# Reworking the routing stretch between the second norm and the expert loop: order on ScalarE, PSUM logits, the u2 split, PE seeds

A Trainium2 kernel in raw Bass, reviewed for correctness before it was run.

## The reference

~~~python
import math
import jax, jax.numpy as jnp
from jax import lax
import numpy as np
D_MODEL = 1024
BATCH = 1
SEQ = 256
DEPTH = 1
POOL_WINDOWS = (2, 4, 8, 16)
POOL_WIDTH = D_MODEL // 2
POOL_GROUP = POOL_WIDTH // len(POOL_WINDOWS)
HEAD_DIM = 64
ATTN_GROUPS = ((128, 1), (512, 4), (2048, 16))
HEADS_PER_GROUP = 4
N_HEADS = HEADS_PER_GROUP * len(ATTN_GROUPS)
ATTN_WIDTH = N_HEADS * HEAD_DIM
ATTN_OUT_WIDTH = HEADS_PER_GROUP * HEAD_DIM
ATTN_BLOCK = 128
ROT_DIM = HEAD_DIM // 4
ROPE_THETA = 500000.0
N_BRANCHES = 2
IN_WIDTH = POOL_WIDTH + 3 * ATTN_WIDTH + N_BRANCHES * D_MODEL
N_EXPERTS = 32
TOP_K = 4
D_EXPERT = D_MODEL
SWIGLU_ALPHA = 1.702
SWIGLU_LIMIT = 7.0
MOE_BLOCK = 256
DN_ALPHA = (2.0 * DEPTH) ** 0.25
DN_BETA = (8.0 * DEPTH) ** -0.25
LN_EPS = 1e-5
NEG_INF = -1e30
kernel_name = "hybrid_pool_dilated_attn_moe_deepnorm_adaln"
def layer_norm(x, g=None, b=None):
    xf = x.astype(jnp.float32)
    mu = jnp.mean(xf, axis=-1, keepdims=True)
    var = jnp.mean(jnp.square(xf - mu), axis=-1, keepdims=True)
    y = (xf - mu) * lax.rsqrt(var + LN_EPS)
    if g is not None:
        y = y * g.astype(jnp.float32) + b.astype(jnp.float32)
    return y.astype(x.dtype)
def pool_mixer(xp, pool_w, pool_scale):
    B, S, _ = xp.shape
    G = len(POOL_WINDOWS)
    xf = xp.reshape(B, S, G, POOL_GROUP).astype(jnp.float32)
    cs = jnp.cumsum(xf, axis=1)
    cs0 = jnp.concatenate([jnp.zeros_like(cs[:, :1]), cs], axis=1)
    t = jnp.arange(S)
    means = []
    for g, w in enumerate(POOL_WINDOWS):
        c_g = cs0[:, :, g]
        lo = jnp.concatenate([jnp.zeros((B, w - 1, POOL_GROUP), jnp.float32),
                              c_g[:, :S - w + 1]], axis=1)
        cnt = jnp.minimum(t + 1, w).astype(jnp.float32)[None, :, None]
        means.append((c_g[:, 1:] - lo) / cnt)
    mixed = (jnp.stack(means, axis=2) - xf).astype(xp.dtype)
    y = jnp.einsum('bsgc,gcd->bsgd', mixed, pool_w).reshape(B, S, POOL_WIDTH)
    return y * pool_scale
def partial_rotary(x, positions):
    half = ROT_DIM // 2
    inv_freq = jnp.power(ROPE_THETA, -jnp.arange(half, dtype=jnp.float32) * (2.0 / ROT_DIM))
    ang = positions.astype(jnp.float32)[..., None] * inv_freq
    cos = jnp.cos(ang)[:, :, None, :]
    sin = jnp.sin(ang)[:, :, None, :]
    xf = x.astype(jnp.float32)
    x1, x2 = xf[..., :half], xf[..., half:ROT_DIM]
    out = jnp.concatenate([x1 * cos - x2 * sin, x2 * cos + x1 * sin, xf[..., ROT_DIM:]], axis=-1)
    return out.astype(x.dtype)
def dilated_window_attention(q, k, v, window, dilation):
    B, S, H, E = q.shape
    n_back = window // dilation
    L = S // dilation
    nb = -(-L // ATTN_BLOCK)
    Lp = nb * ATTN_BLOCK
    def to_blocks(a):
        a = a.reshape(B, L, dilation, H, E).transpose(0, 2, 1, 3, 4)
        a = jnp.pad(a, ((0, 0), (0, 0), (0, Lp - L), (0, 0), (0, 0)))
        return a.reshape(B, dilation, nb, ATTN_BLOCK, H, E)
    def with_prev(a):
        prev = jnp.pad(a[:, :, :-1], ((0, 0), (0, 0), (1, 0), (0, 0), (0, 0), (0, 0)))
        return jnp.concatenate([prev, a], axis=3)
    qb = to_blocks(q)
    kk = with_prev(to_blocks(k))
    vv = with_prev(to_blocks(v))
    s = jnp.einsum('bdnqhe,bdnkhe->bdnhqk', qb, kk,
                   preferred_element_type=jnp.float32) * (E ** -0.5)
    qi = jnp.arange(ATTN_BLOCK)[:, None]
    kj = jnp.arange(2 * ATTN_BLOCK)[None, :]
    dist = ATTN_BLOCK + qi - kj
    band = (dist >= 0) & (dist <= n_back)
    has_prev = (jnp.arange(nb)[:, None, None] > 0) | (kj[None] >= ATTN_BLOCK)
    mask = band[None] & has_prev
    s = jnp.where(mask[None, None, :, None], s, NEG_INF)
    m = jnp.max(s, axis=-1, keepdims=True)
    p = jnp.exp(s - m)
    den = jnp.sum(p, axis=-1, keepdims=True)
    o = jnp.einsum('bdnhqk,bdnkhe->bdnqhe', p.astype(v.dtype), vv,
                   preferred_element_type=jnp.float32)
    o = o / jnp.swapaxes(den, 3, 4)
    lse = jnp.swapaxes((m + jnp.log(den))[..., 0], 3, 4)
    o = o.reshape(B, dilation, Lp, H, E)[:, :, :L].transpose(0, 2, 1, 3, 4).reshape(B, S, H, E)
    lse = lse.reshape(B, dilation, Lp, H)[:, :, :L].transpose(0, 2, 1, 3).reshape(B, S, H)
    return o, lse
def clamped_swiglu_expert(xb, wg, bg, wu, bu, wd, bd):
    g = xb @ wg + bg
    up = xb @ wu + bu
    g = jnp.minimum(g, SWIGLU_LIMIT)
    up = jnp.clip(up, -SWIGLU_LIMIT, SWIGLU_LIMIT)
    h = g * jax.nn.sigmoid(SWIGLU_ALPHA * g) * (up + 1.0)
    return h @ wd + bd
def moe_ffn(u, w_router, b_router, w_gate, b_gate, w_up, b_up, w_down, b_down):
    B, S, D = u.shape
    N = B * S
    A = N * TOP_K
    xt = u.reshape(N, D)
    logits = (xt @ w_router).astype(jnp.float32) + b_router.astype(jnp.float32)
    top_val, top_idx = lax.top_k(logits, TOP_K)
    probs = jax.nn.softmax(top_val, axis=-1)
    eid = top_idx.reshape(A).astype(jnp.int32)
    tid = jnp.arange(A, dtype=jnp.int32) // TOP_K
    wgt = probs.reshape(A)
    order = jnp.argsort(eid)
    se = eid[order]
    counts = jax.ops.segment_sum(jnp.ones((A,), jnp.int32), eid, num_segments=N_EXPERTS)
    offsets = jnp.cumsum(counts) - counts
    padded = (counts + MOE_BLOCK - 1) // MOE_BLOCK * MOE_BLOCK
    pad_ends = jnp.cumsum(padded)
    pad_offsets = pad_ends - padded
    dest = pad_offsets[se] + jnp.arange(A, dtype=jnp.int32) - offsets[se]
    nblk = -(-A // MOE_BLOCK) + N_EXPERTS
    P = nblk * MOE_BLOCK
    row_tok = jnp.full((P,), N, jnp.int32).at[dest].set(tid[order])
    row_w = jnp.zeros((P,), jnp.float32).at[dest].set(wgt[order])
    blk_exp = jnp.minimum(jnp.searchsorted(pad_ends, jnp.arange(nblk) * MOE_BLOCK, side='right'),
                          N_EXPERTS - 1).astype(jnp.int32)
    xpad = jnp.concatenate([xt, jnp.zeros((1, D), xt.dtype)], axis=0)
    xs = xpad[row_tok].reshape(nblk, MOE_BLOCK, D)
    def expert_block(args):
        xb, e = args
        return clamped_swiglu_expert(xb, w_gate[e], b_gate[e], w_up[e], b_up[e], w_down[e], b_down[e])
    ys = lax.map(expert_block, (xs, blk_exp)).reshape(P, D)
    out = jax.ops.segment_sum(ys.astype(jnp.float32) * row_w[:, None], row_tok,
                              num_segments=N + 1)[:N]
    return out.astype(u.dtype).reshape(B, S, D)
def setup_inputs(seed: int = 0) -> dict:
    key = jax.random.key(seed)
    ks = jax.random.split(key, 26)
    nrm = lambda k, shape, s: jax.random.normal(k, shape, jnp.float32) * s
    Dd, L = D_MODEL, DEPTH
    G = len(POOL_WINDOWS)
    x = jax.random.normal(ks[0], (BATCH, SEQ, Dd), jnp.float32)
    c = jax.random.normal(ks[1], (BATCH, Dd), jnp.float32)
    offs = jax.random.randint(ks[2], (BATCH, 1), 0, 4096, jnp.int32)
    positions = (jnp.arange(SEQ, dtype=jnp.int32)[None, :] + offs).astype(jnp.int32)
    return {
        "x": x,
        "c": c,
        "positions": positions,
        "w_ada": nrm(ks[3], (L, Dd, 6 * Dd), 0.1 * Dd ** -0.5),
        "b_ada": nrm(ks[4], (L, 6 * Dd), 0.01),
        "w_in": nrm(ks[5], (L, Dd, IN_WIDTH), Dd ** -0.5),
        "pool_w": nrm(ks[6], (L, G, POOL_GROUP, POOL_GROUP), POOL_GROUP ** -0.5),
        "pool_scale": 1.0 + nrm(ks[7], (L, POOL_WIDTH), 0.1),
        "w_pool_out": nrm(ks[8], (L, POOL_WIDTH, Dd), POOL_WIDTH ** -0.5),
        "w_attn_out": nrm(ks[9], (L, ATTN_OUT_WIDTH, Dd), ATTN_OUT_WIDTH ** -0.5),
        "w_o": nrm(ks[10], (L, Dd, Dd), DN_BETA * Dd ** -0.5),
        "ln1_g": 1.0 + nrm(ks[11], (L, Dd), 0.02),
        "ln1_b": nrm(ks[12], (L, Dd), 0.02),
        "w_router": nrm(ks[13], (L, Dd, N_EXPERTS), Dd ** -0.5),
        "b_router": nrm(ks[14], (L, N_EXPERTS), 0.01),
        "w_gate": nrm(ks[15], (L, N_EXPERTS, Dd, D_EXPERT), Dd ** -0.5),
        "b_gate": nrm(ks[16], (L, N_EXPERTS, D_EXPERT), 0.01),
        "w_up": nrm(ks[17], (L, N_EXPERTS, Dd, D_EXPERT), Dd ** -0.5),
        "b_up": nrm(ks[18], (L, N_EXPERTS, D_EXPERT), 0.01),
        "w_down": nrm(ks[19], (L, N_EXPERTS, D_EXPERT, Dd), DN_BETA * D_EXPERT ** -0.5),
        "b_down": nrm(ks[20], (L, N_EXPERTS, Dd), 0.01),
        "ln2_g": 1.0 + nrm(ks[21], (L, Dd), 0.02),
        "ln2_b": nrm(ks[22], (L, Dd), 0.02),
    }
def reference(x, c, positions, w_ada, b_ada, w_in, pool_w, pool_scale, w_pool_out, w_attn_out,
              w_o, ln1_g, ln1_b, w_router, b_router, w_gate, b_gate, w_up, b_up, w_down, b_down,
              ln2_g, ln2_b):
    B, S, D = x.shape
    splits = [POOL_WIDTH, POOL_WIDTH + ATTN_WIDTH, POOL_WIDTH + 2 * ATTN_WIDTH,
              POOL_WIDTH + 3 * ATTN_WIDTH, POOL_WIDTH + 3 * ATTN_WIDTH + D_MODEL]
    for l in range(DEPTH):
        ada = jax.nn.silu(c) @ w_ada[l] + b_ada[l]
        shift1, scale1, gate1, shift2, scale2, gate2 = jnp.split(ada[:, None, :], 6, axis=-1)
        u = layer_norm(x) * (1.0 + scale1) + shift1
        proj = u @ w_in[l]
        xp, q, k, v, g_p, g_a = jnp.split(proj, splits, axis=-1)
        pool_y = pool_mixer(xp, pool_w[l], pool_scale[l])
        q = partial_rotary(q.reshape(B, S, N_HEADS, HEAD_DIM), positions)
        k = partial_rotary(k.reshape(B, S, N_HEADS, HEAD_DIM), positions)
        v = v.reshape(B, S, N_HEADS, HEAD_DIM)
        outs, lses = [], []
        for gi, (window, dilation) in enumerate(ATTN_GROUPS):
            hs = slice(gi * HEADS_PER_GROUP, (gi + 1) * HEADS_PER_GROUP)
            o, lse = dilated_window_attention(q[:, :, hs], k[:, :, hs], v[:, :, hs], window, dilation)
            outs.append(o)
            lses.append(lse)
        mix_w = jax.nn.softmax(jnp.stack(lses, axis=0), axis=0)
        attn = jnp.sum(mix_w[..., None] * jnp.stack(outs, axis=0), axis=0)
        attn = attn.reshape(B, S, ATTN_OUT_WIDTH).astype(x.dtype)
        merged = (jax.nn.sigmoid(g_p) * (pool_y @ w_pool_out[l])
                  + jax.nn.sigmoid(g_a) * (attn @ w_attn_out[l]))
        mix = merged @ w_o[l]
        x = layer_norm(DN_ALPHA * x + (1.0 + gate1) * mix, ln1_g[l], ln1_b[l])
        u2 = layer_norm(x) * (1.0 + scale2) + shift2
        ffn = moe_ffn(u2, w_router[l], b_router[l], w_gate[l], b_gate[l], w_up[l], b_up[l],
                      w_down[l], b_down[l])
        x = layer_norm(DN_ALPHA * x + (1.0 + gate2) * ffn, ln2_g[l], ln2_b[l])
    return x
_drawn_inputs = setup_inputs
def setup_inputs(seed=0):
    import zlib
    import numpy as np
    out = dict(_drawn_inputs(seed))
    spreads = {}
    factors = {'b_router': 3.385,
     'b_gate': 22.614,
     'b_up': 33.017,
     'b_down': 8.0,
     'ln2_g': 7.593,
     'ln2_b': 7.795}
    for name, (base, spread) in spreads.items():
        noise = np.random.default_rng([zlib.crc32(name.encode()), seed]).standard_normal(out[name].shape)
        drawn = base * np.exp(spread * noise) if base else spread * noise
        out[name] = __import__('jax').numpy.asarray(drawn.astype(out[name].dtype))
    for name, factor in factors.items():
        out[name] = (out[name] * factor).astype(out[name].dtype)
    return out
~~~

## The kernel before

This version passed the check below.

Parts that the change does not touch are left out, as marked.

~~~python
import math
from contextlib import ExitStack
import numpy as np
import concourse.bass as bass
from concourse import mybir
F32 = mybir.dt.float32
BF16 = mybir.dt.bfloat16
I32 = mybir.dt.int32
U32 = mybir.dt.uint32
ALU = mybir.AluOpType
ACT = mybir.ActivationFunctionType
AX = mybir.AxisListType
P = 128
D = 1024
S = 256
NT = S // P
KT = D // P
HALF = 512
POOL_WIDTH = D // 2
POOL_WINDOWS = (2, 4, 8, 16)
PG = len(POOL_WINDOWS)
HEAD_DIM = 64
GROUPS = ((128, 1), (512, 4), (2048, 16))
NG = len(GROUPS)
HEAD_SLOTS = 4
ATTN_WIDTH = NG * HEAD_SLOTS * HEAD_DIM
QT = ATTN_WIDTH // P
ROT_DIM = HEAD_DIM // 4
ROPE_THETA = 500000.0
NE = 32
TOP_K = 4
CAP = 64
CHUNKS = S // CAP - 1
SWIGLU_ALPHA = 1.702
SWIGLU_LIMIT = 7.0
DN_ALPHA = 2.0 ** 0.25
LN_EPS = 1e-5
NEG_INF = -1e30
SLOT = 4096
SLOTS = 8
FRONT_SLOTS = 6
UNITS = 6
BODY = 4
TURNS = NE // BODY
DVE_KT = 6
FRONT = [("ada", 0), ("ada", 1), ("ada", 2), ("ada", 3), ("in", 1), ("in", 2), ("in", 3), ("ada", 4),
# ... lines 47 to 49 left out
IN_COLS = [(0, 512), (512, 1024), (1024, 1536), (1536, 2048), (2048, 2560), (2560, 2816)] + \
          [(2816 + 512 * j, 3328 + 512 * j) for j in range(4)]
SLOT_OF = {u: n % FRONT_SLOTS for n, u in enumerate(FRONT)}
TURN_OF = {u: n // FRONT_SLOTS + 1 for n, u in enumerate(FRONT)}
FILLS = [sum(n % FRONT_SLOTS == s for n in range(len(FRONT))) if s < FRONT_SLOTS else 0 for s in range(SLOTS)]
RING = [6, 7, 2, 3, 4, 5, 0, 1]
C_IDENT, C_PERM, C_TRI = 0, 128, 256
C_RANKS, C_EXPERTS, C_PICK, C_RCNT = 384, 448, 480, 512
C_FREQ, C_EPS, C_DROP1, C_DROP2, C_ONE = 576, 577, 578, 579, 580
N_CONST = 581
PADDED = NE + 2
TWO_PI_PARTS = []
# ... lines 62 to 66 left out
ROUND = 1.5 * 2.0 ** 23
# ... lines 68 to 98 left out
def layer_kernel(nc, x, c, positions, w_ada, b_ada, w_in, pool_w, pool_scale, w_pool_out, w_attn_out, w_o,
# ... lines 100 to 102 left out
    with ctx:
        def sb(name, shape, dt=F32):
            return ctx.enter_context(nc.sbuf_tensor(name, shape, dt))
        def sem(name):
            return ctx.enter_context(nc.semaphore(name))
# ... lines 108 to 120 left out
        small = sb("small", [P, 104])
        def view(t, start, size, dt=F32, parts=P):
            a = t[0:parts, start:start + size]
            return a if dt is F32 else a.bitcast(dt)
# ... lines 125 to 136 left out
        xn = ln_tok[:, :].rearrange("p (t n) -> p t n", t=NT)
        u2 = xn
        u_t = feat_region[:, :].rearrange("p (k t) -> p k t", k=KT)
        xp_t = view(pool_region, 0, PG * S).rearrange("p (g t) -> p g t", g=PG)
# ... lines 141 to 143 left out
        pool_tmp = gates[:, 12:16, :]
        bias_raw = view(gate_region, 0, 2 * D, parts=96).rearrange("p (m n) -> p m n", m=2)
        attn_t = view(attn_region, 0, 2 * S).rearrange("p (j t) -> p j t", j=2)
        ada_acc = acc_region[:, :].rearrange("p (b n) -> p b n", b=2)
        ada_rows = row_region[:, :].rearrange("p (r n) -> p r n", r=4)
        pool_w_sb = view(row_region, 3584, PG * P).rearrange("p (g d) -> p g d", g=PG)
        b_ada_raw = view(feat_region, 0, HALF, parts=96)
        c_col, c_silu, c_sig = small[:, 0:8], small[:, 8:16], small[:, 16:24]
        shift1, scale1 = small[:, 24:32], small[:, 32:40]
        stats = small[:, 40:64].rearrange("p (t h s) -> p t h s", t=NT, h=2)
        moments = small[:, 64:68].rearrange("p (t s) -> p t s", t=NT)
        std, rstd = small[:, 68:70], small[:, 70:72]
        row_max, row_sum, row_inv = small[:, 72:74], small[:, 74:76], small[:, 76:78]
        pool_scale_c = small[:, 78:82]
        most_f, most_all = small[:, 82:83], small[:, 83:84]
        most_i = small[:, 84:85].bitcast(I32)
        one_bf = small[:, 85:86].bitcast(BF16)
        pick_rows = small[:, 86:102].bitcast(BF16)
        logits = view(attn_region, 0, 64).rearrange("p (t e) -> p t e", t=NT)
        top_v = view(attn_region, 64, 16).rearrange("p (t k) -> p t k", t=NT)
        top_i = view(attn_region, 80, 16, U32).rearrange("p (t k) -> p t k", t=NT)
        top_f = view(attn_region, 96, 16).rearrange("p (t k) -> p t k", t=NT)
        top_e = view(attn_region, 112, 8).rearrange("p (t k) -> p t k", t=NT)
        top_n, top_s, top_r = (view(attn_region, 120 + 2 * k, 2) for k in range(3))
        terms = view(attn_region, 128, NT * TOP_K * NE).rearrange("p (t k e) -> p t k e", t=NT, k=TOP_K)
        weight = view(attn_region, 384, NT * PADDED).rearrange("p (t e) -> p t e", t=NT)
        rank1 = view(attn_region, 452, NT * PADDED).rearrange("p (t e) -> p t e", t=NT)
        chosen = view(attn_region, 520, 32, BF16).rearrange("p (t e) -> p t e", t=NT)
        b_router_sb = router_w[0:1, KT, :]
        tri_bf = view(attn_region, 584, 64, BF16)
        chosen_f = terms[:, :, 0, :]
        u2_parts = view(gate_region, 0, 3072, BF16).rearrange("p (m t n) -> p m t n", m=3, t=NT)
        y = view(gate_region, 3072, HALF)
        gate_min = view(gate_region, 3584, HALF)
# ... lines 178 to 184 left out
        pick_tok = view(row_region, 384, 128, BF16).rearrange("p (b t r) -> p b t r", b=2, t=NT)
        pick_bias = view(row_region, 512, 64, BF16, parts=96).rearrange("p (b r) -> p b r", b=2)
        late_rank = view(row_region, 576, 2).rearrange("p (t r) -> p t r", t=NT)
        scaled_ident = view(acc_region, 0, P)
        gate2_halves = view(row_region, 1024, HALF)
        y_late = view(ln_tok, 1024, HALF)
        ident = const[:, C_IDENT:C_IDENT + P]
        ranks = const[:, C_RANKS:C_RANKS + CAP]
        one = const[:, C_ONE:C_ONE + 1]
        eps = const[:, C_EPS:C_EPS + 1]
        bank = [ctx.enter_context(nc.psum_tensor(f"bank{b}", [P, HALF], F32)) for b in range(8)]
        T_BANKS = (4, 0, 1)
        G_BANK, U_BANK, Y_BANK, M_BANK = bank[4], bank[5], bank[6], bank[7]
# ... lines 198 to 255 left out
        attn_done = sem("attn_done")
        attn_t_ready = sem("attn_t_ready")
        pool_chain = sem("pool_chain")
        pooled = sem("pooled")
        branch_done = sem("branch_done")
        merged = sem("merged")
        mix_done = sem("mix_done")
        u2_ready = sem("u2_ready")
        u2_t_done = sem("u2_t_done")
        u2_t_ready = sem("u2_t_ready")
        part_ready = sem("part_ready")
        rest_ready = sem("rest_ready")
        logits_done = sem("logits_done")
        top_ready = sem("top_ready")
        top_exp_ready = sem("top_exp_ready")
        weight_ready = sem("weight_ready")
        weight_t_done = sem("weight_t_done")
        weight_t_ready = sem("weight_t_ready")
        rank_done = sem("rank_done")
        tri_ready = sem("tri_ready")
        moe_chain = sem("moe_chain")
        moe_cleared = sem("moe_cleared")
        scaled_ready = sem("scaled_ready")
        y_cleared = sem("y_cleared")
        scatter_t_cleared = sem("scatter_t_cleared")
# ... lines 281 to 307 left out
        JOB_GATES = len(jobs)
        jobs += [(("in", 6 + n // 2), n % 2) for n in range(8)]
        JOB_POOL = len(jobs)
# ... lines 311 to 316 left out
        def _(sp):
            for t in range(NT):
                sp.dma_start(x_tok[:, t, :], x[0, t * P:(t + 1) * P, :]).then_inc(ld_x[t], 16)
            sp.wait_ge(raw_cleared, 1)
            for m in range(3):
                sp.dma_start(b_ada_raw[32 * m:32 * m + 12, :],
                             b_ada[0].rearrange("(j n) -> j n", j=12)).then_inc(ld_b_ada, 16)
            def wait_used(u):
# ... lines 325 to 328 left out
                elif u[0] == "in":
                    sp.wait_ge(job_done, max(n for n, (v, _) in enumerate(jobs) if v == u) + 1)
                elif u[0] == "o":
                    sp.wait_ge(mix_done, 2 * NT)
# ... lines 333 to 339 left out
            for m in range(SLOTS):
# ... lines 341 to 344 left out
                sp.dma_start(expert_view(m), expert_source(m // UNITS, m % UNITS)) \
                  .then_inc(slot_landed[RING[m]], 16)
            sp.wait_ge(u2_ready, 2 * NT)
            for r, w in enumerate((ln2_g, ln2_b)):
                sp.dma_start(ln_rows[:, r, :], w.to_broadcast([P, D])).then_inc(ld_ln2, 16)
# ... lines 350 to 367 left out
            for t in range(NT):
                for hf in range(2):
                    cols = slice(hf * HALF, (hf + 1) * HALF)
                    sp.wait_ge(out_ready, 2 * t + hf + 1)
                    sp.dma_start(out[0, t * P:(t + 1) * P, cols], x_tok[:, t, cols]).then_inc(out_written, 16)
            sp.wait_ge(out_written, 16 * 2 * NT)
        @block.scalar
        def _(act):
            act.dma_start(c_col, c[0].rearrange("(k p) -> p k", p=P), allow_slow_non_contiguous=True).then_inc(ld_c, 16)
            act.dma_start(const[:, :], const_table).then_inc(ld_const, 16)
            act.wait_ge(ld_c, 16)
# ... lines 379 to 382 left out
            for t in range(NT):
                act.wait_ge(moments_ready, t + 1)
                nc.scalar.activation(std[:, t:t + 1], moments[:, t, 1:2], ACT.Sqrt, bias=eps).then_inc(std_ready, 1)
            act.dma_start(pos_i, positions.to_broadcast([P, S])).then_inc(ld_pos, 16)
            act.dma_start(masks, mask_table.rearrange("p (g k n) -> p g k n", g=NG, k=2)).then_inc(ld_masks, 16)
# ... lines 388 to 391 left out
            act.dma_start(pool_scale_c, pool_scale[0].rearrange("(g d) -> d g", g=PG),
                          allow_slow_non_contiguous=True).then_inc(ld_pool, 16)
            act.dma_start(router_w[:, 0:KT, :], w_router[0].rearrange("(k p) e -> p k e", p=P)) \
               .then_inc(ld_router, 16)
# ... lines 396 to 401 left out
            def row(j):
                act.wait_ge(acc_read, j + 1)
                r = j - 4
                nc.scalar.activation(ada_rows[:, r // 2, (r % 2) * HALF:(r % 2 + 1) * HALF], bank[5][:, :],
                                     ACT.Copy, bias=0.0 if r // 2 == 1 else 1.0).then_inc(row_ready, 1)
            def job(n):
                act.wait_ge(job_done, n + 1)
# ... lines 409 to 446 left out
            for s in range(HEAD_SLOTS):
                for t in range(NT):
                    act.wait_ge(scores_read, 2 * s + t + 1)
                    part = probs[:, 384 * t:384 * t + 384 * (t + 1)]
                    nc.scalar.activation(part, part, ACT.Exp, bias=row_max[:, t:t + 1],
                                         accum_out=row_sum[:, t:t + 1]).then_inc(exp_ready, 1)
                job(JOB_GATES + 2 * s)
# ... lines 454 to 473 left out
            for hf in range(2):
                act.dma_start(y[hf * CAP:hf * CAP + NE, :], b_down[0][:, hf * HALF:(hf + 1) * HALF]) \
                   .then_inc(ld_b_down, 16)
            def norm_std(t, k):
                act.wait_ge(moments_ready, 2 + 2 * t + k + 1)
                nc.scalar.activation(std[:, t:t + 1], moments[:, t, 1:2], ACT.Sqrt, bias=eps).then_inc(std_ready, 1)
            def u2_t_half(t, b):
                act.wait_ge(u2_t_done, 2 * t + b + 1)
                nc.scalar.activation(u_t[:, 4 * b:4 * b + 4, t * P:(t + 1) * P],
                                     bank[6 + b][:, :].rearrange("p (k t) -> p k t", k=4),
                                     ACT.Copy).then_inc(u2_t_ready, 1)
            def part(t, m):
                if m > 0:
                    act.wait_ge(rest_ready, 2 * t + m)
                nc.scalar.activation(u2_parts[:, m, t, :], u2[:, t, :], ACT.Copy).then_inc(part_ready, 1)
            def top_exp(t):
                act.wait_ge(top_ready, t + 1)
                nc.scalar.activation(top_e[:, t, :], top_v[:, t, 0:TOP_K], ACT.Exp, bias=top_n[:, t:t + 1],
                                     accum_out=top_s[:, t:t + 1]).then_inc(top_exp_ready, 1)
            nc.scalar.activation(scaled_ident, ident, ACT.Copy, scale=DN_ALPHA).then_inc(scaled_ready, 1)
            norm_std(0, 0)
            norm_std(0, 1)
            norm_std(1, 0)
            act.wait_ge(mix_done, 2 * NT)
            for b in range(2):
                u2_t_half(0, b)
            part(0, 0)
            norm_std(1, 1)
            nc.scalar.activation(tri_bf, const[:, C_TRI:C_TRI + P], ACT.Copy).then_inc(tri_ready, 1)
            part(0, 1)
            for b in range(2):
                u2_t_half(1, b)
            top_exp(0)
            part(1, 0)
            part(0, 2)
            act.wait_ge(u2_ready, 2 * NT)
            for hf in range(2):
                last = nc.scalar.activation(gate2_halves[hf * CAP:(hf + 1) * CAP, :],
                                            ada_rows[hf * CAP:(hf + 1) * CAP, 3, hf * HALF:(hf + 1) * HALF], ACT.Copy)
            last.then_inc(gate2_ready, 1)
            top_exp(1)
            part(1, 1)
            part(1, 2)
            act.wait_ge(weight_t_done, 1)
            act.wait_ge(scatter_t_cleared, 1)
            for hf in range(2):
                rows = slice(hf * CAP, hf * CAP + NE)
                last = nc.scalar.activation(scatter_t[rows, 1, hf:4:2, :],
                                            U_BANK[rows, 0:S].rearrange("p (t n) -> p t n", t=NT), ACT.Copy)
            last.then_inc(weight_t_ready, 1)
            act.wait_ge(gather_done, 1)
            nc.scalar.activation(x_sel[:, 0], M_BANK[:, :].rearrange("p (k r) -> p k r", k=KT), ACT.Copy) \
              .then_inc(misc_read, 1)
            with act.Fori(0, TURNS) as i:
# ... lines 528 to 555 left out
            for t in range(NT):
                act.wait_ge(final_moments, t + 1)
                nc.scalar.activation(std[:, t:t + 1], moments[:, t, 1:2], ACT.Sqrt, bias=eps).then_inc(final_std, 1)
        @block.vector
        def _(dve):
            counts = {}
            def step(ins, s=dve_chain):
                counts[s.name] = counts.get(s.name, 0) + 1
                ins.then_inc(s, 1)
                dve.wait_ge(s, counts[s.name])
            def split(raw, parts):
                step(nc.vector.tensor_copy(parts, raw))
                for drop in (C_DROP1, C_DROP2):
# ... lines 569 to 594 left out
            for t in range(NT):
                dve.wait_ge(ld_x[t], 16)
                norm(x_tok, xn, t, t + 1).then_inc(xn_ready, 1)
            def ada(j):
                if j >= 2:
# ... lines 600 to 657 left out
            for s in range(HEAD_SLOTS):
                for t in range(NT):
                    dve.wait_ge(scores_done, 2 * s + t + 1)
                    if t == 0:
                        part = probs[:, 0:384]
                        step(nc.vector.scalar_tensor_tensor(
                            out=part.rearrange("p (g n) -> p g n", g=NG),
                            in0=bank[0][:, 0:384].rearrange("p (g n) -> p g n", g=NG), scalar=HEAD_DIM ** -0.5,
                            in1=masks[:, :, 1, :], op0=ALU.mult, op1=ALU.add))
                    else:
                        part = probs[:, 384:1152]
                        flat = masks.rearrange("p g k n -> p (g k n)")
                        step(nc.vector.scalar_tensor_tensor(
                            out=part[:, 0:512], in0=bank[1][:, :], scalar=HEAD_DIM ** -0.5,
                            in1=flat[:, 0:512], op0=ALU.mult, op1=ALU.add))
                        step(nc.vector.scalar_tensor_tensor(
                            out=part[:, 512:768], in0=bank[2][:, 0:256], scalar=HEAD_DIM ** -0.5,
                            in1=flat[:, 512:768], op0=ALU.mult, op1=ALU.add))
                    step(nc.vector.tensor_reduce(row_max[:, t:t + 1], part, AX.X, ALU.max, negate=True),
                         scores_read)
                for t in range(NT):
                    part = probs[:, 384 * t:384 * t + 384 * (t + 1)]
                    dve.wait_ge(exp_ready, 2 * s + t + 1)
                    step(nc.vector.reciprocal(row_inv[:, t:t + 1], row_sum[:, t:t + 1]))
                    step(nc.vector.tensor_scalar(part, part, row_inv[:, t:t + 1], None, ALU.mult), probs_ready)
                ada(8 + s)
            for n in range(KT // 2):
                dve.wait_ge(job_read, JOB_POOL + 2)
                dve.wait_ge(branch_done, n + 1)
                gp, ga = gates[:, 2 * n:2 * n + 2, :], gates[:, KT + 2 * n:KT + 2 * n + 2, :]
                bp, ba = (bank[b + n % 2][:, :].rearrange("p (j t) -> p j t", j=2) for b in (6, 0))
                step(nc.vector.tensor_tensor(gp, gp, bp, ALU.mult))
                step(nc.vector.tensor_tensor(ga, ga, ba, ALU.mult))
                step(nc.vector.tensor_tensor(gp, gp, ga, ALU.add), merged)
            dve.wait_ge(row_ready, 8)
            for t in range(NT):
                for hf in range(2):
                    cols = slice(hf * HALF, (hf + 1) * HALF)
                    dve.wait_ge(mix_done, 2 * t + hf + 1)
                    step(nc.vector.tensor_tensor(xn[:, t, cols], bank[2 + 2 * t + hf][:, :], ada_rows[:, 0, cols],
                                                 ALU.mult))
                    step(nc.vector.scalar_tensor_tensor(out=x_tok[:, t, cols], in0=x_tok[:, t, cols],
                                                        scalar=DN_ALPHA, in1=xn[:, t, cols],
                                                        op0=ALU.mult, op1=ALU.add))
                    step(nc.vector.bn_stats(stats[:, t, hf, :], x_tok[:, t, cols]))
                dve.wait_ge(ld_ln1, 32)
                scaled_norm(x_tok, x_tok, t, 2 + 2 * t + 1, ln_rows[:, 0, :], ln_rows[:, 1, :])
                scaled_norm(x_tok, u2, t, 2 + 2 * t + 2, ada_rows[:, 2, :], ada_rows[:, 1, :], u2_ready)
            step(nc.vector.memset(weight[:, :, NE:PADDED], 0.0), moe_chain)
            step(nc.vector.memset(rank1[:, :, NE:PADDED], 0.0), moe_chain)
            for t in range(NT):
                dve.wait_ge(logits_done, t + 1)
                step(nc.vector.tensor_copy(logits[:, t, :], bank[4 + t][:, 0:NE]), moe_chain)
                step(nc.vector.max(top_v[:, t, :], logits[:, t, :]), moe_chain)
                step(nc.vector.tensor_scalar(top_n[:, t:t + 1], top_v[:, t, 0:1], -1.0, None, ALU.mult), top_ready)
                step(nc.vector.max_index(top_i[:, t, :], top_v[:, t, :], logits[:, t, :]), moe_chain)
                step(nc.vector.tensor_copy(top_f[:, t, :], top_i[:, t, :]), moe_chain)
                dve.wait_ge(top_exp_ready, t + 1)
                step(nc.vector.reciprocal(top_r[:, t:t + 1], top_s[:, t:t + 1]), moe_chain)
                step(nc.vector.tensor_scalar(top_e[:, t, :], top_e[:, t, :], top_r[:, t:t + 1], None, ALU.mult),
                     moe_chain)
                for k in range(TOP_K):
                    ins = nc.vector.tensor_scalar(terms[:, t, k, :], const[:, C_EXPERTS:C_EXPERTS + NE],
                                                  top_f[:, t, k:k + 1], top_e[:, t, k:k + 1],
                                                  ALU.is_equal, ALU.mult)
                step(ins, moe_chain)
                step(nc.vector.tensor_reduce(weight[:, t, 0:NE], terms[:, t].rearrange("p k e -> p e k"),
                                             AX.X, ALU.add), moe_chain)
            step(nc.vector.tensor_scalar(chosen, weight[:, :, 0:NE], 0.0, None, ALU.is_gt), weight_ready)
            step(nc.vector.tensor_scalar(chosen_f, weight[:, :, 0:NE], 0.0, None, ALU.is_gt), moe_chain)
            dve.wait_ge(rank_done, 1)
            step(nc.vector.scalar_tensor_tensor(out=rank1[:, :, 0:NE],
                                                in0=Y_BANK[:, 0:NT * NE].rearrange("p (t e) -> p t e", t=NT),
                                                scalar=1.0, in1=chosen_f, op0=ALU.add, op1=ALU.mult), moe_chain)
            def pick_expert(e, b):
                col = rank1[:, :, bass.ds(e, 1)].to_broadcast([P, NT, CAP])
                return nc.vector.tensor_tensor(pick_tok[:, b], ranks.unsqueeze(1).to_broadcast([P, NT, CAP]),
                                               col, ALU.is_equal)
            def pick_biases(e, b):
                col = const[0:96, C_PICK:C_PICK + NE + 1][:, bass.ds(e, 1)].to_broadcast([96, CAP])
                return nc.vector.tensor_scalar(pick_bias[:, b, :], col, 1.0, None, ALU.mult)
# ... lines 739 to 742 left out
            step(nc.vector.tensor_tensor(scatter[:, :, 64:128], ranks.unsqueeze(1).to_broadcast([P, NT, CAP]),
                                         rank1[:, :, 0:1].to_broadcast([P, NT, CAP]), ALU.is_equal), moe_chain)
            nc.vector.tensor_tensor(scatter[:, :, 64:128], scatter[:, :, 64:128],
                                    weight[:, :, 0:1].to_broadcast([P, NT, CAP]), ALU.mult).then_inc(scatter_ready, 1)
            step(nc.vector.tensor_reduce(most_f, rank1[:, :, 0:NE], AX.XY, ALU.max), most_f_ready)
            dve.wait_ge(gate2_ready, 1)
            base = counts[moe_chain.name]
            own = 3
            with dve.Fori(0, TURNS) as i:
                for j in range(BODY):
                    def chain(ins, k):
                        ins.then_inc(moe_chain, 1)
                        dve.wait_ge(moe_chain, i * (BODY * own) + (base + j * own + k + 1))
                    dve.wait_ge(gate_done, i * BODY + (j + 1))
                    nc.vector.tensor_scalar(gate_min, G_BANK[:, :], SWIGLU_LIMIT, None, ALU.min) \
# ... lines 758 to 817 left out
            for t in range(NT):
# ... lines 819 to 830 left out
                for hf in range(2):
                    cols = slice(hf * HALF, (hf + 1) * HALF)
                    nc.vector.scalar_tensor_tensor(out=x_tok[:, t, cols], in0=x_tok[:, t, cols],
                                                   scalar=rstd[:, t:t + 1], in1=ln_rows[:, 1, cols],
                                                   op0=ALU.mult, op1=ALU.add).then_inc(out_ready, 1)
        @block.gpsimd
        def _(pool):
            count = [0]
            def step(ins):
                count[0] += 1
                ins.then_inc(pool_chain, 1)
                pool.wait_ge(pool_chain, count[0])
            nc.gpsimd.memset(b_ada_raw, 0.0).then_inc(raw_cleared, 1)
            pool.wait_ge(job_read, JOB_GATES)
            src = xp_t
            for k in range(PG):
                dst = (mixed, pool_tmp)[k % 2]
                if k == 1:
                    pool.wait_ge(ld_bias, 96)
                step(nc.gpsimd.tensor_copy(dst[:, k:PG, 0:1 << k], src[:, k:PG, 0:1 << k]))
                step(nc.gpsimd.tensor_tensor(dst[:, k:PG, 1 << k:S], src[:, k:PG, 1 << k:S],
                                             src[:, k:PG, 0:S - (1 << k)], ALU.add))
                src = dst
            for g, w in enumerate(POOL_WINDOWS):
                sums = (mixed, pool_tmp)[g % 2]
                rcnt = const[:, C_RCNT + 16 * g:C_RCNT + 16 * g + 16]
                step(nc.gpsimd.tensor_tensor(mixed[:, g, 0:16], sums[:, g, 0:16], rcnt, ALU.mult))
                step(nc.gpsimd.tensor_scalar(mixed[:, g, 16:S], sums[:, g, 16:S], 1.0 / w, None, ALU.mult))
            nc.gpsimd.tensor_tensor(mixed, mixed, xp_t, ALU.subtract).then_inc(pooled, 1)
            pool.wait_ge(merged, KT // 2)
            nc.gpsimd.memset(y, 0.0).then_inc(y_cleared, 1)
            pool.wait_ge(moments_ready, 2 + 2 * NT - 1)
            nc.gpsimd.memset(scatter, 0.0).then_inc(moe_cleared, 1)
            for t in range(NT):
                for m in range(2):
                    pool.wait_ge(part_ready, (1, 2, 3, 5)[2 * t + m])
                    pool.wait_ge(u2_t_done, 2 * (t + 1))
                    nc.gpsimd.tensor_tensor(u2[:, t, :], u2[:, t, :], u2_parts[:, m, t, :], ALU.subtract) \
                      .then_inc(rest_ready, 1)
            pool.wait_ge(part_ready, 3 * NT)
            nc.gpsimd.memset(scatter_t[:, 1], 0.0).then_inc(scatter_t_cleared, 1)
            pool.wait_ge(ld_b_down, 32)
            pool.wait_ge(gate2_ready, 1)
            pool.wait_ge(weight_t_ready, 1)
            nc.gpsimd.tensor_tensor(y, y, gate2_halves, ALU.mult).then_inc(y_ready, 1)
            pool.wait_ge(most_f_ready, 1)
            nc.gpsimd.partition_all_reduce(most_all, most_f, P, bass.bass_isa.ReduceOp.max).then_inc(most_all_ready, 1)
            pool.wait_ge(most_all_ready, 1)
            nc.gpsimd.tensor_copy(most_i, most_all).then_inc(most_ready, 1)
        @block.tensor
        def _(pe):
# ... lines 882 to 889 left out
            for j in range(4):
                landed(pe, ("ada", j))
                w = unit_view(("ada", j))
                for q in range(4):
                    for k in range(DVE_KT, KT):
                        nc.tensor.matmul(bank[4 + q][:, j:j + 1], w[:, k, q * P:(q + 1) * P], c_silu[:, k:k + 1],
                                         start=k == DVE_KT, stop=False)
                if j == 0:
                    pe.wait_ge(pick_ready, 1)
                    pe.wait_ge(parts_ready, 1)
                for q in range(4):
                    nc.tensor.matmul(bank[4 + q][:, j:j + 1], ada_parts[:, q * P:(q + 1) * P],
                                     pick_rows[0:96, j:j + 1], start=False, stop=False)
                pe.wait_ge(acc_ready, j + 1)
                for q in range(4):
# ... lines 905 to 907 left out
            def row(j):
# ... lines 909 to 913 left out
                nc.tensor.matmul(bank[5][:, :], pick_rows[0:96, j:j + 1].to_broadcast([96, P]), ada_parts[:, :],
                                 start=False, stop=True).then_inc(acc_read, 1)
            def job(n):
                u, part = jobs[n]
# ... lines 918 to 936 left out
            def partner(n):
# ... lines 938 to 940 left out
                nc.tensor.matmul(bank[2 + n % 2][:, :], const[:, C_PERM:C_PERM + P],
                                 qk[:, 2 * n:2 * n + 2, :].rearrange("p j t -> p (j t)"),
                                 start=True, stop=True).then_inc(partner_done, 1)
            job(0)
            for n in range(1, 7):
# ... lines 946 to 955 left out
            for s in range(HEAD_SLOTS):
# ... lines 957 to 976 left out
                for g in range(NG):
# ... lines 978 to 980 left out
                    nc.tensor.matmul(bank[3][rows, c0:c0 + S], v_tok[:, 0, cols], probs_t[:, g, 0:S],
                                     start=g == 0, stop=False)
                    last = nc.tensor.matmul(bank[3][rows, c0 + P:c0 + S], v_tok[:, 1, cols], probs_t[:, g, S:S + P],
                                            start=False, stop=g == NG - 1)
                if s == HEAD_SLOTS - 1:
                    last.then_inc(attn_done, 1)
# ... lines 987 to 991 left out
            for n in range(2):
                pe.wait_ge(job_read, JOB_POOL + n - 1)
                for q in range(2):
                    g = 2 * n + q
                    last = nc.tensor.matmul(job_bank(JOB_POOL + n)[:, q * S:(q + 1) * S], pool_w_sb[:, g, :],
                                            mixed[:, g, :], start=True, stop=True)
                last.then_inc(job_done, 1)
            row(10)
# ... lines 1000 to 1004 left out
            landed(pe, ("pool_out", 0))
            for n in range(KT // 2):
                if n >= 2:
                    pe.wait_ge(merged, n - 1)
                for w, src, kk, b in ((wp, xp_t, 4, 6), (wa, attn_t, 2, 0)):
                    for q in range(2):
                        f = 2 * n + q
                        for k in range(kk):
                            last = nc.tensor.matmul(bank[b + n % 2][:, q * S:(q + 1) * S],
                                                    w[:, k, f * P:(f + 1) * P], src[:, k, :],
                                                    start=k == 0, stop=k == kk - 1)
                last.then_inc(branch_done, 1)
            def seed(t):
                for hf in range(2):
                    nc.tensor.matmul(bank[2 * t + hf][:, :], scaled_ident, x_tok[:, t, hf * HALF:(hf + 1) * HALF],
                                     start=True, stop=False)
            pe.wait_ge(row_ready, 8)
            pe.wait_ge(merged, KT // 2)
            for t in range(NT):
                for hf in range(2):
                    for k in range(KT):
                        u = ("o", k // 4)
                        if t == 0 and hf == 0 and k % 4 == 0:
                            landed(pe, u)
                        last = nc.tensor.matmul(bank[2 + 2 * t + hf][:, :], gates[:, k, t * P:(t + 1) * P],
                                                unit_view(u)[:, k % 4, hf * HALF:(hf + 1) * HALF],
                                                start=k == 0, stop=k == KT - 1)
                    last.then_inc(mix_done, 1)
            for t in range(NT):
                for k in range(KT):
                    if k % 4 == 0:
                        pe.wait_ge(u2_ready, 2 * t + k // 4 + 1)
                    last = nc.tensor.transpose(bank[6 + k // 4][:, (k % 4) * P:(k % 4 + 1) * P],
                                               u2[:, t, k * P:(k + 1) * P], ident)
                    if k % 4 == 3:
                        last.then_inc(u2_t_done, 1)
                if t == 0:
                    pe.wait_ge(scaled_ready, 1)
                    seed(0)
                    pe.wait_ge(ld_router, 32)
                for k in range(KT):
                    if k % 4 == 0:
                        pe.wait_ge(u2_t_ready, 2 * t + k // 4 + 1)
                    nc.tensor.matmul(bank[4 + t][:, 0:NE], u_t[:, k, t * P:(t + 1) * P], router_w[:, k, :],
                                     start=k == 0, stop=False)
                nc.tensor.matmul(bank[4 + t][:, 0:NE], one[0:1, :].to_broadcast([1, P]), b_router_sb,
                                 start=False, stop=True).then_inc(logits_done, 1)
                if t == 0:
                    pe.wait_ge(moments_ready, 2 + 2 * NT)
                    seed(1)
            pe.wait_ge(weight_ready, 1)
            pe.wait_ge(tri_ready, 1)
            nc.tensor.matmul(Y_BANK[:, 0:NE], tri_bf, chosen[:, 0, :], start=True, stop=True)
            nc.tensor.matmul(Y_BANK[:, NE:2 * NE], one_bf[:, 0:1].to_broadcast([P, P]), chosen[:, 0, :],
                             start=True, stop=False)
            nc.tensor.matmul(Y_BANK[:, NE:2 * NE], tri_bf, chosen[:, 1, :], start=False, stop=True) \
              .then_inc(rank_done, 1)
            for t in range(NT):
                for hf in range(2):
                    last = nc.tensor.matmul(U_BANK[hf * CAP:hf * CAP + NE, t * P:(t + 1) * P],
                                            weight[:, t, 0:NE], ident, start=True, stop=True)
            last.then_inc(weight_t_done, 1)
            def gather(b):
                for k in range(KT):
                    for t in range(NT):
                        for m in range(3):
                            last = nc.tensor.matmul(M_BANK[:, k * CAP:(k + 1) * CAP],
                                                    u2_parts[:, m, t, k * P:(k + 1) * P], pick_tok[:, b, t, :],
                                                    start=(t, m) == (0, 0), stop=(t, m) == (NT - 1, 2))
                return last
# ... lines 1075 to 1106 left out
            pe.wait_ge(picked, 1)
            pe.wait_ge(part_ready, 3 * NT)
            gather(0).then_inc(gather_done, 1)
            with pe.Fori(0, TURNS) as i:
# ... lines 1111 to 1181 left out
            for t in range(NT):
                combine(t, (NE - 1) % 2, y, True).then_inc(combined, 1)
INPUTS = ["x", "c", "positions", "w_ada", "b_ada", "w_in", "pool_w", "pool_scale", "w_pool_out", "w_attn_out",
          "w_o", "ln1_g", "ln1_b", "w_router", "b_router", "w_gate", "b_gate", "w_up", "b_up", "w_down", "b_down",
          "ln2_g", "ln2_b"]
def kernel(**inputs):
# ... lines 1188 to 1193 left out
    aps = [nc.dram_tensor(name, a.shape, mybir.dt.from_np(a.dtype), kind="ExternalInput").ap()
           for name, a in arrays.items()]
    out = nc.dram_tensor("out", (1, S, D), F32, kind="ExternalOutput").ap()
# ... lines 1197 to 1200 left out
~~~

## The change

The change shortens the critical path from the second layer norm to expert selection. Top-k reads the router logits straight from PSUM, and the zeroing of the padding columns moves ahead of the mix. One of the four residual subtractions that split u2 into bf16 parts moves from GpSimd to VectorE. ScalarE loads the Exp table early and reaches the first softmax sooner, and the second token tile's PE seeds are spread around its logits.

~~~diff
--- before.py
+++ after.py
@@ -158,9 +158,8 @@
         most_f, most_all = small[:, 82:83], small[:, 83:84]
         most_i = small[:, 84:85].bitcast(I32)
         one_bf = small[:, 85:86].bitcast(BF16)
         pick_rows = small[:, 86:102].bitcast(BF16)
-        logits = view(attn_region, 0, 64).rearrange("p (t e) -> p t e", t=NT)
         top_v = view(attn_region, 64, 16).rearrange("p (t k) -> p t k", t=NT)
         top_i = view(attn_region, 80, 16, U32).rearrange("p (t k) -> p t k", t=NT)
         top_f = view(attn_region, 96, 16).rearrange("p (t k) -> p t k", t=NT)
         top_e = view(attn_region, 112, 8).rearrange("p (t k) -> p t k", t=NT)
@@ -264,8 +263,9 @@
         u2_t_done = sem("u2_t_done")
         u2_t_ready = sem("u2_t_ready")
         part_ready = sem("part_ready")
         rest_ready = sem("rest_ready")
+        rest_dve_ready = sem("rest_dve_ready")
         logits_done = sem("logits_done")
         top_ready = sem("top_ready")
         top_exp_ready = sem("top_exp_ready")
         weight_ready = sem("weight_ready")
@@ -482,10 +482,12 @@
                 nc.scalar.activation(u_t[:, 4 * b:4 * b + 4, t * P:(t + 1) * P],
                                      bank[6 + b][:, :].rearrange("p (k t) -> p k t", k=4),
                                      ACT.Copy).then_inc(u2_t_ready, 1)
             def part(t, m):
-                if m > 0:
-                    act.wait_ge(rest_ready, 2 * t + m)
+                if (t, m) == (1, 1):
+                    act.wait_ge(rest_dve_ready, 1)
+                elif m > 0:
+                    act.wait_ge(rest_ready, (1, 2, 0, 3)[2 * t + m - 1])
                 nc.scalar.activation(u2_parts[:, m, t, :], u2[:, t, :], ACT.Copy).then_inc(part_ready, 1)
             def top_exp(t):
                 act.wait_ge(top_ready, t + 1)
                 nc.scalar.activation(top_e[:, t, :], top_v[:, t, 0:TOP_K], ACT.Exp, bias=top_n[:, t:t + 1],
@@ -499,21 +501,22 @@
                 u2_t_half(0, b)
             part(0, 0)
             norm_std(1, 1)
             nc.scalar.activation(tri_bf, const[:, C_TRI:C_TRI + P], ACT.Copy).then_inc(tri_ready, 1)
+            nc.scalar.activation(top_e[:, 0, 0:1], eps, ACT.Exp)
             part(0, 1)
+            act.wait_ge(u2_ready, 2 * NT)
+            part(1, 0)
+            top_exp(0)
             for b in range(2):
                 u2_t_half(1, b)
-            top_exp(0)
-            part(1, 0)
+            part(1, 1)
             part(0, 2)
-            act.wait_ge(u2_ready, 2 * NT)
             for hf in range(2):
                 last = nc.scalar.activation(gate2_halves[hf * CAP:(hf + 1) * CAP, :],
                                             ada_rows[hf * CAP:(hf + 1) * CAP, 3, hf * HALF:(hf + 1) * HALF], ACT.Copy)
             last.then_inc(gate2_ready, 1)
             top_exp(1)
-            part(1, 1)
             part(1, 2)
             act.wait_ge(weight_t_done, 1)
             act.wait_ge(scatter_t_cleared, 1)
             for hf in range(2):
@@ -688,8 +691,10 @@
                 bp, ba = (bank[b + n % 2][:, :].rearrange("p (j t) -> p j t", j=2) for b in (6, 0))
                 step(nc.vector.tensor_tensor(gp, gp, bp, ALU.mult))
                 step(nc.vector.tensor_tensor(ga, ga, ba, ALU.mult))
                 step(nc.vector.tensor_tensor(gp, gp, ga, ALU.add), merged)
+            step(nc.vector.memset(weight[:, :, NE:PADDED], 0.0), moe_chain)
+            step(nc.vector.memset(rank1[:, :, NE:PADDED], 0.0), moe_chain)
             dve.wait_ge(row_ready, 8)
             for t in range(NT):
                 for hf in range(2):
                     cols = slice(hf * HALF, (hf + 1) * HALF)
@@ -702,16 +707,14 @@
                     step(nc.vector.bn_stats(stats[:, t, hf, :], x_tok[:, t, cols]))
                 dve.wait_ge(ld_ln1, 32)
                 scaled_norm(x_tok, x_tok, t, 2 + 2 * t + 1, ln_rows[:, 0, :], ln_rows[:, 1, :])
                 scaled_norm(x_tok, u2, t, 2 + 2 * t + 2, ada_rows[:, 2, :], ada_rows[:, 1, :], u2_ready)
-            step(nc.vector.memset(weight[:, :, NE:PADDED], 0.0), moe_chain)
-            step(nc.vector.memset(rank1[:, :, NE:PADDED], 0.0), moe_chain)
             for t in range(NT):
                 dve.wait_ge(logits_done, t + 1)
-                step(nc.vector.tensor_copy(logits[:, t, :], bank[4 + t][:, 0:NE]), moe_chain)
-                step(nc.vector.max(top_v[:, t, :], logits[:, t, :]), moe_chain)
+                logits = bank[4 + t][:, 0:NE]
+                step(nc.vector.max(top_v[:, t, :], logits), moe_chain)
                 step(nc.vector.tensor_scalar(top_n[:, t:t + 1], top_v[:, t, 0:1], -1.0, None, ALU.mult), top_ready)
-                step(nc.vector.max_index(top_i[:, t, :], top_v[:, t, :], logits[:, t, :]), moe_chain)
+                step(nc.vector.max_index(top_i[:, t, :], top_v[:, t, :], logits), moe_chain)
                 step(nc.vector.tensor_copy(top_f[:, t, :], top_i[:, t, :]), moe_chain)
                 dve.wait_ge(top_exp_ready, t + 1)
                 step(nc.vector.reciprocal(top_r[:, t:t + 1], top_s[:, t:t + 1]), moe_chain)
                 step(nc.vector.tensor_scalar(top_e[:, t, :], top_e[:, t, :], top_r[:, t:t + 1], None, ALU.mult),
@@ -722,8 +725,13 @@
                                                   ALU.is_equal, ALU.mult)
                 step(ins, moe_chain)
                 step(nc.vector.tensor_reduce(weight[:, t, 0:NE], terms[:, t].rearrange("p k e -> p e k"),
                                              AX.X, ALU.add), moe_chain)
+                if t == 0:
+                    dve.wait_ge(part_ready, 3)
+                    dve.wait_ge(u2_t_done, 2 * NT)
+                    nc.vector.tensor_tensor(u2[:, 1, :], u2[:, 1, :], u2_parts[:, 0, 1, :], ALU.subtract) \
+                      .then_inc(rest_dve_ready, 1)
             step(nc.vector.tensor_scalar(chosen, weight[:, :, 0:NE], 0.0, None, ALU.is_gt), weight_ready)
             step(nc.vector.tensor_scalar(chosen_f, weight[:, :, 0:NE], 0.0, None, ALU.is_gt), moe_chain)
             dve.wait_ge(rank_done, 1)
             step(nc.vector.scalar_tensor_tensor(out=rank1[:, :, 0:NE],
@@ -860,14 +868,13 @@
             pool.wait_ge(merged, KT // 2)
             nc.gpsimd.memset(y, 0.0).then_inc(y_cleared, 1)
             pool.wait_ge(moments_ready, 2 + 2 * NT - 1)
             nc.gpsimd.memset(scatter, 0.0).then_inc(moe_cleared, 1)
-            for t in range(NT):
-                for m in range(2):
-                    pool.wait_ge(part_ready, (1, 2, 3, 5)[2 * t + m])
-                    pool.wait_ge(u2_t_done, 2 * (t + 1))
-                    nc.gpsimd.tensor_tensor(u2[:, t, :], u2[:, t, :], u2_parts[:, m, t, :], ALU.subtract) \
-                      .then_inc(rest_ready, 1)
+            for t, m, parts in ((0, 0, 1), (0, 1, 2), (1, 1, 4)):
+                pool.wait_ge(part_ready, parts)
+                pool.wait_ge(u2_t_done, 2 * (t + 1))
+                nc.gpsimd.tensor_tensor(u2[:, t, :], u2[:, t, :], u2_parts[:, m, t, :], ALU.subtract) \
+                  .then_inc(rest_ready, 1)
             pool.wait_ge(part_ready, 3 * NT)
             nc.gpsimd.memset(scatter_t[:, 1], 0.0).then_inc(scatter_t_cleared, 1)
             pool.wait_ge(ld_b_down, 32)
             pool.wait_ge(gate2_ready, 1)
@@ -1013,12 +1020,11 @@
                             last = nc.tensor.matmul(bank[b + n % 2][:, q * S:(q + 1) * S],
                                                     w[:, k, f * P:(f + 1) * P], src[:, k, :],
                                                     start=k == 0, stop=k == kk - 1)
                 last.then_inc(branch_done, 1)
-            def seed(t):
-                for hf in range(2):
-                    nc.tensor.matmul(bank[2 * t + hf][:, :], scaled_ident, x_tok[:, t, hf * HALF:(hf + 1) * HALF],
-                                     start=True, stop=False)
+            def seed(t, hf):
+                nc.tensor.matmul(bank[2 * t + hf][:, :], scaled_ident, x_tok[:, t, hf * HALF:(hf + 1) * HALF],
+                                 start=True, stop=False)
             pe.wait_ge(row_ready, 8)
             pe.wait_ge(merged, KT // 2)
             for t in range(NT):
                 for hf in range(2):
@@ -1039,9 +1045,10 @@
                     if k % 4 == 3:
                         last.then_inc(u2_t_done, 1)
                 if t == 0:
                     pe.wait_ge(scaled_ready, 1)
-                    seed(0)
+                    seed(0, 0)
+                    seed(0, 1)
                     pe.wait_ge(ld_router, 32)
                 for k in range(KT):
                     if k % 4 == 0:
                         pe.wait_ge(u2_t_ready, 2 * t + k // 4 + 1)
@@ -1050,9 +1057,11 @@
                 nc.tensor.matmul(bank[4 + t][:, 0:NE], one[0:1, :].to_broadcast([1, P]), b_router_sb,
                                  start=False, stop=True).then_inc(logits_done, 1)
                 if t == 0:
                     pe.wait_ge(moments_ready, 2 + 2 * NT)
-                    seed(1)
+                    seed(1, 0)
+                else:
+                    seed(1, 1)
             pe.wait_ge(weight_ready, 1)
             pe.wait_ge(tri_ready, 1)
             nc.tensor.matmul(Y_BANK[:, 0:NE], tri_bf, chosen[:, 0, :], start=True, stop=True)
             nc.tensor.matmul(Y_BANK[:, NE:2 * NE], one_bf[:, 0:1].to_broadcast([P, P]), chosen[:, 0, :],
~~~

## The check

The check is the build for the chip, then a run in the instruction-level simulator with its race detector on. The run must end, and the outputs must be finite and agree with the reference within bounds. The ways it can end:

A. it passes
B. a data race: two accesses to the same memory (SBUF, PSUM or DRAM) that nothing orders, a PSUM bank conflict among them
C. a semaphore race: a wait that different increments can meet, or an increment or clear that is not ordered with a wait and can change what the wait sees
D. deadlock or hang: instructions wait on each other for ever, whether the build finds the cycle, the simulator stops, or the run times out
E. NaN or inf turns up in an output or on the way
F. wrong values: finite, but they differ from the reference by more than the check allows
G. a read of memory that was never written or still holds another tile's data, or an access out of bounds
H. the build refuses the kernel: no space, an operand or instruction that the hardware rules do not allow, or a check of the builder such as low-precision accumulation
I. the chip stops the program with an error

## The review, before the run

**The u2 split (highest risk: in-place updates across four engines).** ScalarE now issues `part` in the order (0,0), (0,1), (1,0), (1,1), (0,2), (1,2), so `part_ready` reads 1 to 6 in that order.
- GpSimd runs (0,0) at 1, (0,1) at 2 and (1,1) at 4. Each value is the completion of exactly the part it subtracts.
- VectorE subtracts (1,0) at `part_ready` 3, which is `part(1, 0)`.
- ScalarE's table `(1, 2, 0, 3)[2 * t + m - 1]` gives 1 for (0,1), 2 for (0,2) and 3 for (1,2). Part (1,1) waits on `rest_dve_ready` instead.
- GpSimd's (1,1) update follows VectorE's write through `rest_dve_ready`, then `part(1, 1)`, then `part_ready` 4.
- PE's transposes of `u2[:, 1]` are covered by `dve.wait_ge(u2_t_done, 2 * NT)`.
- `part(1, 0)` now runs before `u2_t_half(1, b)`, and `act.wait_ge(u2_ready, 2 * NT)` moved ahead of it, so its input is complete.

Each of these semaphores has one incrementing engine, so no wait can be met by the wrong increment.

**Deadlock.** `top_exp(0)` needs `top_ready` 1, hence `logits_done` 1, hence `u2_t_half(0, b)`, which is earlier on ScalarE. VectorE's subtraction needs `u2_t_done` 4, which PE reaches without any later ScalarE work. `logits_done` 2 needs `u2_t_half(1, b)`, which follows `top_exp(0)`. `part(1, 1)` needs VectorE's tile-0 routing, which needs `top_exp_ready` 1. `part(1, 2)` needs GpSimd's third subtraction, which needs part 4. No cycle.

**Early memsets.** The padding columns are 416–417 and 450–451 (`weight`) and 484–485 and 518–519 (`rank1`). All but the last pair lie in `attn_t`, columns 0–511. VectorE has just waited for `branch_done` 4, whose increment sits on the last matmul reading `attn_t`. Later `terms` (128–383) and the top-k tiles miss these columns. `base` comes from `counts`, so dropping two copies from `moe_chain` shifts the loop waits consistently.

**Logits in PSUM.** `max` and `max_index` read banks 4 and 5. Bank 5 is next written by the weight transposes after `weight_ready`, and bank 4 only later in the expert loop; both come after these stepped reads. Only one streamed tensor is in PSUM, and the Trainium skill's PSUM page exempts even the match-load plus find-index pair from the one-PSUM-input limit. Values are the same fp32.

**Seeds.** Banks 0 to 3 are each seeded once with `start=True`. `seed(1, 1)` follows the `moments_ready` 6 wait in PE order, so `x_tok[:, 1]` is final and bank 3 was read long before. It is no longer covered by `logits_done` 2, so a writer released by that semaphore could overlap its reads of `scaled_ident` or `x_tok`. The visible candidates include writers of `attn_region`, `row_region` and `scatter_t`. The `part_ready` 6 wait before clearing `scatter_t` suggests that it reuses u2's space; its view is not shown.

**Least trusted line.** `nc.scalar.activation(top_e[:, 0, 0:1], eps, ACT.Exp)` writes a cell that `top_exp(0)` rewrites, with no semaphore proving the first write complete. Both writes are on ScalarE, whose queue is strict FIFO, with two activations between them, and nothing reads the dummy value. VectorE reads after `top_exp_ready`. The existing code already takes the last of four `terms` writes as covering the earlier ones. A detector that demanded a wait for same-engine write-after-write would object here. Against older users of column 112 the write is safe: ScalarE waited for `mix_done` 4, which follows PE's `attn_t` reads.

**Numerics.** The subtraction is the same fp32 operation on VectorE. The dummy is exp(1e-5), finite and overwritten.

Chances: A 0.77, B 0.11, C 0.01, D 0.02, E 0.01, F 0.03, G 0.01, H 0.03, I 0.01.

Forecast: A

## The result

The version failed with a data race.

~~~text
RaceCondition: Single-core race (core 0)
WRITE(attn_region) without proper synchronization with prior op WRITE(attn_region) which is Activation instruction #95, but this WRITE is only synchronized with Activation instructions through #93.
Prior Instruction I-552 : ACT Activation out=[dt.float32@attn_region_set+112:[[704, 128], [1, 1]]] in=[dt.float32@const_set+577:[[581, 128], [1, 1]], 0, 1, 0] func=ActivationFunctionType.Exp 
Current Instruction I-558 : ACT Activation wait:S[top_ready]>=1 out=[dt.float32@attn_region_set+112:[[704, 128], [1, 4]], dt.float32@attn_region_set+122:[[704, 128], [1, 1]]] in=[dt.float32@attn_region_set+64:[[704, 128], [1, 4]], dt.float32@attn_region_set+120:[[704, 128], [1, 1]], 1, 0] func=ActivationFunctionType.Exp  update:S[top_exp_ready]++1
~~~

## The repair

A later version passed the same check. Against the failing version:

~~~diff
--- before.py
+++ after.py
@@ -496,19 +496,19 @@
             norm_std(0, 0)
             norm_std(0, 1)
             norm_std(1, 0)
             act.wait_ge(mix_done, 2 * NT)
             for b in range(2):
                 u2_t_half(0, b)
             part(0, 0)
             norm_std(1, 1)
             nc.scalar.activation(tri_bf, const[:, C_TRI:C_TRI + P], ACT.Copy).then_inc(tri_ready, 1)
-            nc.scalar.activation(top_e[:, 0, 0:1], eps, ACT.Exp)
+            nc.scalar.activation(small[:, 102:103], eps, ACT.Exp)
             part(0, 1)
             act.wait_ge(u2_ready, 2 * NT)
             part(1, 0)
             top_exp(0)
             for b in range(2):
                 u2_t_half(1, b)
             part(1, 1)
             part(0, 2)
             for hf in range(2):
~~~

## Why

**The fault.** The change adds this line, meant to bring the Exp table in early:

`nc.scalar.activation(top_e[:, 0, 0:1], eps, ACT.Exp)`

Its destination is live storage. `top_e` starts at column 112 of `attn_region`, so the line writes column 112 on 128 partitions. A few instructions later `top_exp(0)` writes `top_e[:, t, :]` with `t = 0`, columns 112 to 115. The message shows this pair: I-552 writes `attn_region_set+112` one element wide, and I-558 writes the same offset four wide. Column 122 in I-558 is `top_s`, from `accum_out`, and does not overlap.

**Why nothing orders them.** The first write has no `then_inc`. The detector therefore needs proof, through a semaphore that ScalarE has waited on, that this instruction or a later ScalarE instruction had completed.

The message numbers the early Exp 95. Counting back in the printed ScalarE code, `tri_bf` is 94 and `norm_std(1, 1)` is 93. Counting on, if waits take no number (the 92 below assumes this too), `part(0, 1)` is 96, `part(1, 0)` is 97 and `top_exp(0)` is 98. ScalarE's waits up to `top_exp(0)` give this:

- `part(0, 1)` waits `rest_ready` 1, which GpSimd gives after `part_ready` 1, that is `part(0, 0)`, number 92.
- `act.wait_ge(u2_ready, 2 * NT)` is met by VectorE's last `scaled_norm`. That step needs the standard deviation from `norm_std(1, 1)`, number 93. The wait on `std_ready` inside it is in omitted lines, but the reported limit of 93 agrees.
- `top_ready` 1 follows `logits_done` 1, which needs `u2_t_ready` from `u2_t_half(0, b)`, before 92. VectorE's own earlier norms again bring the limit to 93.

Nothing on these paths waits for `tri_ready`, `part_ready` 2 or `part_ready` 3. PE reaches `tri_ready` only after `weight_ready`. GpSimd uses `part_ready` 2 to give `rest_ready` 2, and ScalarE waits for that in `part(0, 2)`, after `top_exp(0)`. VectorE waits `part_ready` 3 after the tile-0 `top_exp_ready`. Proof stops at 93, two short of 95.

So being earlier in ScalarE's program did not count as ordering between two writes of the same bytes.

**The repair.** Its only changed line sends the result to `small[:, 102:103]`. `small` is `[P, 104]`, and the last printed view is `pick_rows`, columns 86 to 101, so no printed view covers column 102. The early Exp and `top_exp(0)` then share no byte, and no ordering is needed. This is a cure rather than a silencing: the overlap is gone. No printed line reads the value in either version, and `eps` with `ACT.Exp` is unchanged, so the early use of Exp is kept.

The repaired version passed with every other part of the change in place. That clears, for this check, the ScalarE order, the subtraction moved to VectorE, the logits read from PSUM, the early memsets and the split seeds.

**Not settled.** The runs do not show whether a `then_inc` on the early Exp and a ScalarE wait before `top_exp(0)` would also have passed (not run). They do not show how much time the early table load saves.

## On a chip

Harm is unlikely, though nothing was run on a chip: the Trainium skill's ScalarE page gives about 93 ns of overlap between back-to-back ACTIVATEs, and two copies of 1024 columns stand between the two writes. Even a first write that landed after `top_exp(0)`'s, but before VectorE rescales `top_e`, would change little: until then the cell should hold exp(max − max) = 1, and the stray value is about 1.00001 if the `eps` column holds `LN_EPS`. This rests on that page and the code.

## The review in hindsight

The review picked the right line as least trusted, named the pair of writes and said a detector that wants a wait for same-engine write-after-write would object. It then put B at 0.11 and forecast A.

The step that went wrong is the conclusion drawn from a true statement, "Both writes are on ScalarE, whose queue is strict FIFO, with two activations between them". It took issue order to be ordering enough for the check.

The supporting precedent does not fit. The four `terms` writes go to disjoint slices, and the `step` on the last of them is waited on before the read. That shows a later instruction's semaphore covering earlier ones. Here no ScalarE instruction from the early Exp onward had its completion reach ScalarE again before `top_exp(0)`.

The code gave the warning. VectorE's and GpSimd's `step` wait on the engine's own semaphore after an instruction, and the new line has no `then_inc`. Tracing what `u2_ready` 4 and `top_ready` 1 prove about ScalarE would have stopped at `norm_std(1, 1)`, before the write in question.

## What to carry to other kernels

When a change adds an instruction only for its side effect, such as an early table load, give it a destination that nothing else touches. Where two compute instructions of one engine, ScalarE, VectorE or GpSimd, write the same bytes under this race detector, find the semaphore wait or explicit drain before the second, and trace a wait back to the completion of the first, or of a later compute instruction on that engine. Program order alone did not count, even for a value nobody reads.
